# Ten seven-product quads in the attention projections, with SBUF rearranged around them: operand slots, x staging, square scratch and grouped bias/logit tiles

A Trainium2 kernel in Tile, reviewed for correctness before it was run.

## The reference

~~~python
import math
import jax
import jax.numpy as jnp
from jax import lax
import numpy as np
D_MODEL = 4096
BATCH = 1
SEQ = 256
DEPTH = 1
MIX_W = D_MODEL
HEAD_DIM = 128
ATTN_W = MIX_W // 2
CONV_W = MIX_W - ATTN_W
N_ATTN_HEADS = ATTN_W // HEAD_DIM
N_CONV_GROUPS = CONV_W // HEAD_DIM
BLOCK = 256
TOPK = 3
QCHUNK = 32
CONV_WIDTH = 3
NUM_BUCKETS = 32
MAX_DISTANCE = 128
EPS = 1e-6
PROJ_W = 4 * ATTN_W + 4 * CONV_W
kernel_name = "hymba_moba_shortconv_t5bias"
def rmsnorm(x, g):
    xf = x.astype(jnp.float32)
    y = xf * lax.rsqrt(jnp.mean(xf * xf, axis=-1, keepdims=True) + EPS)
    return (y * g.astype(jnp.float32)).astype(x.dtype)
def rel_bucket(dist):
    n = jnp.maximum(dist, 0)
    max_exact = NUM_BUCKETS // 2
    nf = jnp.maximum(n, 1).astype(jnp.float32)
    large = max_exact + (jnp.log(nf / max_exact) / math.log(MAX_DISTANCE / max_exact)
                         * (NUM_BUCKETS - max_exact)).astype(jnp.int32)
    large = jnp.minimum(large, NUM_BUCKETS - 1)
    return jnp.where(n < max_exact, n, large)
def moba_attention(q, k, v, rel_bias):
    B, S, H, Dh = q.shape
    nb = -(-S // BLOCK)
    s_pad = nb * BLOCK
    pad = ((0, 0), (0, s_pad - S), (0, 0), (0, 0))
    kp = jnp.pad(k, pad)
    vp = jnp.pad(v, pad)
    kb = kp.reshape(B, nb, BLOCK, H, Dh)
    vb = vp.reshape(B, nb, BLOCK, H, Dh)
    kmean = jnp.mean(kb.astype(jnp.float32), axis=2)
    pos = jnp.arange(S)
    qblk = pos // BLOCK
    gate = jnp.einsum('bshd,bnhd->bhsn', q.astype(jnp.float32), kmean)
    past = jnp.arange(nb)[None, :] < qblk[:, None]
    gate = jnp.where(past[None, None], gate, -jnp.inf)
    k_eff = min(TOPK, nb)
    _, sel = lax.top_k(gate, k_eff)
    valid = jnp.arange(k_eff)[None, :] < qblk[:, None]
    kbh = kb.transpose(0, 3, 1, 2, 4)
    vbh = vb.transpose(0, 3, 1, 2, 4)
    bias_tab = rel_bias.T.astype(jnp.float32)
    b_i = jnp.arange(B)[:, None, None, None]
    h_i = jnp.arange(H)[None, :, None, None]
    kin = jnp.arange(BLOCK)
    scale = Dh ** -0.5
    def chunk(c):
        start = c * QCHUNK
        qpos = start + jnp.arange(QCHUNK)
        q_c = lax.dynamic_slice_in_dim(q, start, QCHUNK, 1)
        sel_c = lax.dynamic_slice_in_dim(sel, start, QCHUNK, 2)
        val_c = lax.dynamic_slice_in_dim(valid, start, QCHUNK, 0)
        k_sel = kbh[b_i, h_i, sel_c]
        v_sel = vbh[b_i, h_i, sel_c]
        kpos = sel_c[..., None] * BLOCK + kin
        dist = qpos[None, None, :, None, None] - kpos
        bias_s = bias_tab[h_i[..., None], rel_bucket(dist)]
        l_sel = jnp.einsum('bqhd,bhqnkd->bhqnk', q_c, k_sel).astype(jnp.float32) * scale + bias_s
        l_sel = jnp.where(val_c[None, None, :, :, None], l_sel, -jnp.inf)
        own = start // BLOCK
        k_own = lax.dynamic_slice_in_dim(kp, own * BLOCK, BLOCK, 1)
        v_own = lax.dynamic_slice_in_dim(vp, own * BLOCK, BLOCK, 1)
        dist_o = qpos[:, None] - (own * BLOCK + kin)[None, :]
        bias_o = bias_tab[:, rel_bucket(dist_o)]
        l_own = jnp.einsum('bqhd,bkhd->bhqk', q_c, k_own).astype(jnp.float32) * scale + bias_o[None]
        l_own = jnp.where((dist_o >= 0)[None, None], l_own, -jnp.inf)
        logits = jnp.concatenate([l_sel.reshape(B, H, QCHUNK, k_eff * BLOCK), l_own], axis=-1)
        p = jax.nn.softmax(logits, axis=-1).astype(v.dtype)
        p_sel = p[..., :k_eff * BLOCK].reshape(B, H, QCHUNK, k_eff, BLOCK)
        p_own = p[..., k_eff * BLOCK:]
        return (jnp.einsum('bhqnk,bhqnkd->bqhd', p_sel, v_sel)
                + jnp.einsum('bhqk,bkhd->bqhd', p_own, v_own))
    out = lax.map(chunk, jnp.arange(S // QCHUNK))
    return jnp.moveaxis(out, 0, 1).reshape(B, S, H, Dh)
def short_conv(u, w):
    S = u.shape[1]
    up = jnp.pad(u, ((0, 0), (CONV_WIDTH - 1, 0), (0, 0)))
    y = up[:, 0:S] * w[0]
    for j in range(1, CONV_WIDTH):
        y = y + up[:, j:j + S] * w[j]
    return y
def setup_inputs(seed: int = 0) -> dict:
    key = jax.random.key(seed)
    ks = jax.random.split(key, 8)
    x = jax.random.normal(ks[0], (BATCH, SEQ, D_MODEL), jnp.float32)
    norm_gain = 1.0 + 0.02 * jax.random.normal(ks[1], (DEPTH, D_MODEL), jnp.float32)
    w_in = jax.random.normal(ks[2], (DEPTH, D_MODEL, PROJ_W), jnp.float32) * D_MODEL ** -0.5
    conv_w = jax.random.normal(ks[3], (DEPTH, CONV_WIDTH, CONV_W), jnp.float32) * CONV_WIDTH ** -0.5
    w_out = jax.random.normal(ks[4], (DEPTH, ATTN_W + CONV_W, D_MODEL), jnp.float32) * (ATTN_W + CONV_W) ** -0.5
    rel_bias = 0.5 * jax.random.normal(ks[5], (NUM_BUCKETS, N_ATTN_HEADS), jnp.float32)
    final_gain = 1.0 + 0.02 * jax.random.normal(ks[6], (D_MODEL,), jnp.float32)
    return {"x": x, "norm_gain": norm_gain, "w_in": w_in, "conv_w": conv_w,
            "w_out": w_out, "rel_bias": rel_bias, "final_gain": final_gain}
def reference(x, norm_gain, w_in, conv_w, w_out, rel_bias, final_gain):
    B, S, _ = x.shape
    split_at = [ATTN_W, 2 * ATTN_W, 3 * ATTN_W, 4 * ATTN_W,
                4 * ATTN_W + CONV_W, 4 * ATTN_W + 2 * CONV_W, 4 * ATTN_W + 3 * CONV_W]
    h = x
    for l in range(DEPTH):
        u = rmsnorm(h, norm_gain[l])
        proj = jnp.einsum('bsd,df->bsf', u, w_in[l])
        q, k, v, z_a, hc, b_gate, c_gate, z_c = jnp.split(proj, split_at, axis=-1)
        q = q.reshape(B, S, N_ATTN_HEADS, HEAD_DIM)
        k = k.reshape(B, S, N_ATTN_HEADS, HEAD_DIM)
        v = v.reshape(B, S, N_ATTN_HEADS, HEAD_DIM)
        attn = moba_attention(q, k, v, rel_bias).reshape(B, S, ATTN_W) * jax.nn.silu(z_a)
        conv = b_gate * short_conv(c_gate * hc, conv_w[l]) * jax.nn.silu(z_c)
        mixed = jnp.concatenate([attn, conv], axis=-1)
        h = h + jnp.einsum('bsf,fd->bsd', mixed, w_out[l])
    return rmsnorm(h, final_gain)
_drawn_inputs = setup_inputs
def setup_inputs(seed=0):
    import zlib
    import numpy as np
    out = dict(_drawn_inputs(seed))
    spreads = {}
    factors = {'norm_gain': 3.477, 'final_gain': 7.926, 'rel_bias': 5.913}
    for name, (base, spread) in spreads.items():
        noise = np.random.default_rng([zlib.crc32(name.encode()), seed]).standard_normal(out[name].shape)
        drawn = base * np.exp(spread * noise) if base else spread * noise
        out[name] = jnp.asarray(drawn.astype(out[name].dtype))
    for name, factor in factors.items():
        out[name] = (out[name] * factor).astype(out[name].dtype)
    return out
~~~

## The kernel before

This version passed the check below.

~~~python
from contextlib import ExitStack
import numpy as np
import concourse.bass as bass
import concourse.tile as tile
from concourse import mybir
from concourse._compat import with_exitstack
from concourse.masks import make_identity
F32 = mybir.dt.float32
F32R = mybir.dt.float32r
BF16 = mybir.dt.bfloat16
AF = mybir.ActivationFunctionType
ALU = mybir.AluOpType
AX = mybir.AxisListType
P = 128
S = 256
D = 4096
KT = D // P
NQ = KT // 2
H = 16
HG = 4
NDP = 4
EPS = 1e-6
SCALE = 128 ** -0.5
MASKED = -1e30
B = 512
QUAD = 4 * B
WARM = 10
PRE_FROM = 2
T1S = 8
T1_LEAD = 3
COPY = 32
T1_AT = 26
AHEAD = 2
PATS = {"7": "PSPSPSPSPSPSPSPP", "8": "PSPSSPSPSSPSPSPP", "n": "PSPSPSPSSPSPSPSP",
        "9": "PSPSSPSSPSSPSSPP", "m": "PSPSSPSPSSPSPSSP", "e": "PSPSPSPSPSPSSPPP", "f": "PSPSSPSPSSPSSPPP"}
KIND = "01999999" "99999999" "099e"
RING = 3
SLOT = 4
LO = 4
HI = 2
OUT_AT = (12, 18, 20, 26, 30, 40)
TS = (5, 7, 9, 11)
AHEAD_HI = 8
LEAD = 2
KEPT = 13
BUCKETS = 32
COPIES = 32
EDGES = [16, 19, 21, 24, 27, 31, 35, 40, 46, 52, 59, 67, 77, 87, 99, 113]
SEVEN = (0, 2, 4, 6, 8, 10, 12, 14, 11)
EIGHT = (1, 3, 5, 7, 9, 13, 15)
FIRST0 = (1, 3, 5, 7, 0, 9, 2, 8, 4, 10, 6, 12, 11, 14, 13, 15)
FIRST = (1, 3, 5, 7, 0, 9, 8, 2, 6, 4, 10, 11, 12, 13, 14, 15)
SECOND = (0, 11, 2, 4, 1, 6, 3, 8, 5, 10, 7, 12, 9, 14, 13, 15)
SWAP = {1: 2, 2: 1, 3: 5, 5: 3, 4: 6, 6: 4, 7: 8, 8: 7}
N_PAIRS = 16
PAIRS = [x for g in range(4) for x in (((0, 1), g), ((2, 3), g))]
PAIRS += [x for g in range(4) for x in (((4, 6), g), ((7, 5), g))]
def in_order(pattern, seven, eight):
    a, b = iter(seven), iter(eight)
    return tuple(next(a) if x == "S" else next(b) for x in pattern)
def of(pattern):
    n = pattern.count("S")
    return in_order(pattern, SEVEN[:n], EIGHT + SEVEN[n:]), set(SEVEN[:n])
ORDERS, SEVENS = zip(*([(FIRST0, {8, 10, 12, 14}), (SECOND, {4, 6, 8, 10, 12, 14})]
                       + [of(PATS[k]) for k in KIND[2:N_PAIRS]]
                       + [(FIRST, {8, 6, 10, 12, 14})] + [of(PATS[k]) for k in KIND[N_PAIRS + 1:]]))
BOTH = {q for q in range(NQ) for a, b in ((0, N_PAIRS), (N_PAIRS, N_PAIRS + NDP)) for p in range(a, b)
        if q in SEVENS[p] and any(q not in SEVENS[x] for x in range(p, b))}
SIZES = [8 if q in BOTH else 7 if any(q in x for x in SEVENS) else 4 for q in range(NQ)]
QUADS = [(p, i, q) for p, order in enumerate(ORDERS) for i, q in enumerate(order)]
PRE = [n for n, (p, i, q) in enumerate(QUADS) if q in SEVENS[p] and p >= PRE_FROM]
RAISE = {(1, 1): 4, (1, 3): 6, (1, 6): 0, (1, 8): 2, (1, 10): 11,
         (N_PAIRS, 6): 0, (N_PAIRS, 8): 2, (N_PAIRS, 10): 4, (N_PAIRS, 12): 11}
M_AT = {(15, 3): 1, (15, 5): 3, (15, 7): 5, (15, 8): 7, (15, 9): 0, (15, 10): 8, (15, 11): 9,
        (15, 13): 2, (15, 14): 6, (15, 15): 4, (16, 0): 10, (16, 2): 11, (16, 3): 12, (16, 5): 13,
        (16, 7): 14, (16, 9): 15}
@with_exitstack
def hymba_layer(ctx: ExitStack, tc: tile.TileContext, xT, xres, gain, w, convw, wout,
                relb, onehot, fgain, out):
    nc = tc.nc
    PSUM = bass.MemoryType.PSUM
    ps_ = ctx.enter_context(tc.tile_pool(name="ps", bufs=1, space=PSUM))
    dram = ctx.enter_context(tc.tile_pool(name="dram", bufs=1, space=bass.MemoryType.DRAM))
    const = ctx.enter_context(tc.tile_pool(name="const", bufs=1, side="left"))
    g_sb = const.tile([P, KT], F32, name="g_sb")
    ident = const.tile([P, P], F32, name="ident")
    make_identity(nc, ident)
    rT = const.tile([P, 2], F32, name="rT")
    rQ = const.tile([P, 2], F32, name="rQ")
    cw = const.tile([P, 16, 3], F32, name="cw")
    sx = const.tile([P, 2, NDP], F32, name="sx")
    ss = const.tile([P, 2, NDP + 1], F32, name="ss")
    const.tile([P, 8], F32, name="pad")
    bias_d = dram.tile([H, COPIES, 384], F32, name="bias_d")
    m_d = dram.tile([NQ, P, 4 * P], F32, name="m_d")
    kt = ctx.enter_context(tc.tile_pool(name="kt", bufs=1, side="left"))
    wp = ctx.enter_context(tc.tile_pool(name="wp", bufs=1, side="left"))
    ep = ctx.enter_context(tc.tile_pool(name="ep", bufs=1, side="left"))
    right = ExitStack()
    pool = right.enter_context(tc.tile_pool(name="attn", bufs=1, side="right"))
    cur = {"pool": pool, "p": 0}
    def bank(n):
        return ps_.tile([P, 512], F32, name=f"p{SWAP[n] if cur['p'] % 2 else n}")
    zero = pool.tile([P, 512], BF16, name="zero", tag="qk", bufs=2)
    nc.vector.memset(zero, 0.0)
    warm = bank(1)
    for _ in range(WARM):
        nc.tensor.matmul(warm, zero[:, :P], zero, start=True, stop=True)
    spare = const.tile([P, 2], F32, name="spare")
    nc.scalar.copy(spare, zero[:, :2])
    A = {}
    def g_at(q):
        return 7 if q in BOTH else 0
    def operands(q):
        A[q] = kt.tile([P, SIZES[q], 2, P], F32R, name=f"k{q}")
        return A[q]
    def sums_of(q, c):
        for dst, a, b, op in ((4, 0, 2, ALU.add), (5, 4, 1, ALU.subtract),
                              (6, 3, 5, ALU.subtract), (g_at(q), 0, 1, ALU.subtract)):
            nc.vector.tensor_tensor(c[:, dst], c[:, a], c[:, b], op)
    def parts(dst, c):
        nc.scalar.copy(dst[:, :, 0], c)
        nc.vector.tensor_tensor(dst[:, :, 1], c, dst[:, :, 0].bitcast(F32), ALU.subtract)
    def x_load(q):
        xr = pool.tile([P, 2, S], F32, name="xr", tag="pt", bufs=4)
        nc.sync.dma_start(xr, xT[q].rearrange("p (k t) -> p k t", k=2))
        return xr
    def x_scaled(q, xr):
        c = ep.tile([P, 8, P], F32, name="c", bufs=2)
        for j in range(2):
            nc.scalar.activation(c[:, 2 * j:2 * j + 2], xr[:, j].rearrange("p (a b) -> p a b", a=2),
                                 AF.Copy, scale=g_sb[:, 2 * q + j:2 * q + j + 1])
        return c
    def x_parts(q, xr):
        dst = operands(q)
        if q in SEVENS[0]:
            c = x_scaled(q, xr)
            sums_of(q, c)
            parts(dst, c[:, :SIZES[q]])
            return
        for j in range(2):
            d, xk = dst[:, 2 * j:2 * j + 2], xr[:, j].rearrange("p (a b) -> p a b", a=2)
            g = g_sb[:, 2 * q + j:2 * q + j + 1]
            nc.scalar.activation(d[:, :, 0], xk, AF.Copy, scale=g)
            nc.vector.scalar_tensor_tensor(d[:, :, 1], xk, g, d[:, :, 0].bitcast(F32),
                                           op0=ALU.mult, op1=ALU.subtract)
    def m_load(q):
        c = ep.tile([P, 8, P], F32, name="c", bufs=2)
        nc.sync.dma_start(c[:, :4], m_d[q].rearrange("p (a b) -> p a b", a=4))
        return c
    def m_parts(q, c):
        dst = operands(q)
        if q in SEVENS[N_PAIRS]:
            sums_of(q, c)
            parts(dst, c[:, :SIZES[q]])
        else:
            parts(dst[:, :4], c[:, :4])
    def made_up(q, c):
        sums_of(q, c)
        parts(A[q][:, 4:7], c[:, 4:7])
        parts(A[q][:, g_at(q):g_at(q) + 1], c[:, g_at(q):g_at(q) + 1])
    def squares(n):
        p, t = divmod(n, 2)
        xq = pool.tile([P, 2, B], F32, name="xq", tag="qk"[t]).rearrange("p n c -> p (n c)")
        nc.sync.dma_start(xq, xres[p][:, t * 2 * B:(t + 1) * 2 * B])
        nc.scalar.activation(xq, xq, AF.Square, accum_out=sx[:, t, p:p + 1])
    def rsqrt(dst, v, n):
        s = const.tile([P, n], F32, name="rs_s", tag=f"rs_s{n}")
        nc.scalar.activation(s, v, AF.Sqrt)
        nc.vector.reciprocal(dst, s)
        for i in range(n):
            nc.vector.scalar_tensor_tensor(s[:, i:i + 1], dst[:, i:i + 1], v[:, i:i + 1], s[:, i:i + 1],
                                           op0=ALU.mult, op1=ALU.add)
        nc.vector.reciprocal(dst, s)
    def token_scale():
        s2 = const.tile([P, 2], F32, name="s2x")
        nc.vector.tensor_reduce(s2, sx, axis=AX.X, op=ALU.add)
        nc.vector.tensor_scalar(s2, s2, 0.25 / D, 0.25 * EPS, op0=ALU.mult, op1=ALU.add)
        rsqrt(rT, s2, 2)
        nc.vector.tensor_scalar(rQ, rT, SCALE, None, op0=ALU.mult)
    def r_(t):
        return rT[:, t:t + 1]
    def bias_rows():
        tab = pool.tile([BUCKETS + 1, H], F32, name="tab", tag="lg", bufs=2)
        nc.vector.memset(tab, MASKED)
        nc.sync.dma_start(tab[:BUCKETS], relb)
        oh = pool.tile([BUCKETS + 1, 384], F32, name="oh", tag="bt", bufs=2)
        nc.sync.dma_start(oh, onehot)
        ps = bank(5)
        nc.tensor.matmul(ps[:H, :384], tab, oh, start=True, stop=True)
        row = pool.tile([H, 384], F32, name="row", tag="lg", bufs=2)
        nc.vector.tensor_copy(row, ps[:H, :384])
        return row
    def bias_store(row):
        nc.sync.dma_start(bias_d, row[:, None, :].to_broadcast([H, COPIES, 384]))
    V, Z, Q, K, QK, SM, PT, AM, BT, MT = [{} for _ in range(10)]
    def bias_load(h):
        if h >= H:
            return
        bt = BT[h] = pool.tile([P, 384], F32, name="bt", bufs=2)
        base = bias_d.offset + h * COPIES * 384
        for a in range(0, P, COPIES):
            for c0, c1, at in ((0, S, P - 1), (S, 384, S - 1)):
                nc.sync.dma_start(bt[a:a + COPIES, c0:c1],
                                  bass.AP(tensor=bias_d.tensor, offset=base + at - a,
                                          ap=[[383, COPIES], [1, c1 - c0]]))
    def turn(h, n):
        g, c = h // HG, (h % HG) * P
        ps = bank(n)
        for i, src in enumerate((Q, K)):
            for t in range(2):
                nc.tensor.transpose(ps[:, i * S + t * P:i * S + (t + 1) * P], src[g][:, t, c:c + P], ident)
        QK[h] = pool.tile([P, 512], F32, name="qk", bufs=2)
        nc.scalar.copy(QK[h], ps)
    def scores(h, n):
        qk, bt = QK.pop(h), BT.pop(h)
        ps = bank(n)
        nc.tensor.matmul(ps[:, :S], qk[:, P:S], qk[:, S:], start=True, stop=True)
        nc.tensor.matmul(ps[:, S:384], qk[:, :P], qk[:, S:384], start=True, stop=True)
        lg = pool.tile([P, 384], F32, name="lg", bufs=2)
        nc.vector.tensor_tensor(lg, ps[:, :384], bt, ALU.add)
        bias_load(h + 2)
        st = pool.tile([P, 6], F32, name="st", bufs=5)
        for i, (a, b) in enumerate(((0, S), (S, 384))):
            nc.vector.tensor_reduce(st[:, i:i + 1], lg[:, a:b], axis=AX.X, op=ALU.max, negate=True)
            nc.scalar.activation(lg[:, a:b], lg[:, a:b], AF.Exp, bias=st[:, i:i + 1],
                                 accum_out=st[:, 2 + i:3 + i])
        nc.vector.reciprocal(st[:, 4:6], st[:, 2:4])
        SM[h] = lg, st
    def probs(h, n):
        ps = bank(n)
        lg, st = SM[h]
        for j in range(3):
            nc.tensor.transpose(ps[:, j * P:(j + 1) * P], lg[:, j * P:(j + 1) * P], ident)
        PT[h] = pool.tile([P, 2 * S], F32, name="pt", bufs=4)[:, :384]
        nc.scalar.copy(PT[h], ps[:, :384])
    def values(h, n):
        g, c = h // HG, (h % HG) * P
        v, pt = V[g][:, :, c:c + P], PT.pop(h)
        st = SM.pop(h)[1]
        ps = bank(n)
        nc.tensor.matmul(ps[:, :P], pt[:, S:], v[:, 0], start=True, stop=True)
        nc.tensor.matmul(ps[:, P:S], pt[:, :P], v[:, 0], start=True, stop=False)
        nc.tensor.matmul(ps[:, P:S], pt[:, P:S], v[:, 1], start=False, stop=True)
        AM[h] = pool.tile([P, 2, P], F32, name="am", bufs=2)
        for t in range(2):
            nc.vector.scalar_tensor_tensor(AM[h][:, t], ps[:, t * P:(t + 1) * P], st[:, 5 - t:6 - t],
                                           Z[g][:, t, c:c + P], op0=ALU.mult, op1=ALU.mult)
    def m_tile(k):
        if k % 2 == 0:
            if k < H:
                t = ep.tile([P, 8, P], F32, name="c", bufs=2)[:, :4].rearrange("p (k a) c -> p k (a c)", k=2)
            else:
                t = cur["pool"].tile([P, 2, S], F32, name="mt", bufs=2)
            MT[k // 2] = t
        return MT[k // 2][:, k % 2]
    def m_store(k):
        if k % 2:
            nc.sync.dma_start(m_d[k // 2], MT.pop(k // 2).rearrange("p k t -> p (k t)"))
    def mixed(h, n):
        am = AM.pop(h)
        ps = bank(n)
        for t in range(2):
            nc.tensor.transpose(ps[:, t * P:(t + 1) * P], am[:, t], ident)
        nc.scalar.copy(m_tile(h), ps[:, :S])
        m_store(h)
    cv = {}
    right2 = ExitStack()
    def open_conv():
        right.close()
        cur["pool"] = right2.enter_context(tc.tile_pool(name="conv", bufs=1, side="right"))
        nc.sync.dma_start(cw, convw)
    def conv(k, n):
        j = (k % 4) * P
        s, b = cv["s"][:, :, j:j + P], cv["b"][:, :, j:j + P]
        ps = bank(n)
        for t in range(2):
            nc.tensor.transpose(ps[:, t * P:(t + 1) * P], s[:, t], ident)
        for t in range(2):
            nc.tensor.transpose(ps[:, S + t * P:S + (t + 1) * P], b[:, t], ident)
        y = cur["pool"].tile([P, S], F32, name="y", bufs=4)
        nc.scalar.activation(y, ps[:, :S], AF.Copy, scale=cw[:, k, 2:3])
        for i in (1, 2):
            nc.vector.scalar_tensor_tensor(y[:, i:], ps[:, :S - i], cw[:, k, 2 - i:3 - i], y[:, i:],
                                           op0=ALU.mult, op1=ALU.add)
        nc.vector.tensor_tensor(m_tile(16 + k), ps[:, S:], y, ALU.mult)
        m_store(16 + k)
    ENDS = ((3, 1, 1), (2, 1, 0), (4, 0, 0), (8, 0, 1))
    def early(acc):
        es = cur["es"] = ep.tile([P, 4, B], F32, name="es")
        nc.scalar.copy(es[:, 0], acc[1])
        nc.vector.tensor_tensor(es[:, 1], acc[6], es[:, 0], ALU.add)
        nc.vector.tensor_tensor(es[:, 2], acc[7], es[:, 1], ALU.add)
        nc.vector.tensor_tensor(es[:, 1::2], acc[5][:, None, :].to_broadcast([P, 2, B]), es[:, 1:3], ALU.subtract)
    def part(t, n):
        return cur["es"][:, 2 * (1 - t) + n]
    def scaled(e, r):
        nc.scalar.activation(e, e, AF.Copy, scale=r)
    def two_done(dsts, rows):
        for b_, t, n in ENDS:
            nc.vector.scalar_tensor_tensor(dsts[n][:, t], cur["acc"][b_], rows[n][:, t:t + 1], part(t, n),
                                           op0=ALU.mult, op1=ALU.add)
    def qk_end(g):
        Q[g], K[g] = (pool.tile([P, 2, B], F32, name=x) for x in "qk")
        two_done((Q[g], K[g]), (rQ, rT))
    def vz_end(g):
        V[g], Z[g] = (pool.tile([P, 2, B], F32, name=x, tag=y) for x, y in ("vq", "zk"))
        two_done((V[g], Z[g]), (rT, rT))
        nc.scalar.activation(Z[g], Z[g], AF.Silu)
    def hc_end(g):
        if g == 0:
            open_conv()
        h, s = cur["pool"].tile([P, 2, B], F32, name="ch", tag="hz"), cur["pool"].tile([P, 2, B], F32, name="s")
        cv["s"] = s
        two_done((h, s), (rT, rT))
        nc.vector.tensor_tensor(s, s, h, ALU.mult)
    def zb_end(g):
        z, b = cur["pool"].tile([P, 2, B], F32, name="cz", tag="hz"), cur["pool"].tile([P, 2, B], F32, name="b")
        cv["b"] = b
        two_done((z, b), (rT, rT))
        nc.scalar.activation(z, z, AF.Silu)
        nc.vector.tensor_tensor(b, b, z, ALU.mult)
    fin = {}
    def open_out():
        right2.close()
        fin["pool"] = ctx.enter_context(tc.tile_pool(name="fin", bufs=1, side="right"))
        fin["hg"] = fin["pool"].tile([P, 2, D], F32, name="hg")
        out_load(0)
    def out_load(p):
        nc.sync.dma_start(fin["hg"][:, :, 2 * p * B:2 * (p + 1) * B], xres[p].rearrange("p (t f) -> p t f", t=2))
    def gain_load(p):
        gf = fin["gf"] = ep.tile([P, 8, P], F32, name="c", bufs=2).rearrange("p n c -> p (n c)")
        nc.sync.dma_start(gf, bass.AP(tensor=fgain.tensor, offset=fgain.offset + p * 2 * B,
                                      ap=[[0, P], [1, 2 * B]]))
    def row_of(p, t):
        return fin["hg"][:, t, 2 * p * B:2 * (p + 1) * B]
    def pair_of(t):
        return cur["es"][:, 2 * (1 - t):2 * (2 - t)].rearrange("p n c -> p (n c)")
    def out_early(p, acc):
        early(acc)
        if p == NDP - 1:
            for t in (0, 1):
                added(p, t)
        gain_load(p)
    def out_end(p):
        for b_, t, n in ENDS:
            nc.vector.tensor_tensor(part(t, n), cur["acc"][b_], part(t, n), ALU.add)
    def added(p, t):
        nc.vector.tensor_tensor(row_of(p, t), row_of(p, t), pair_of(t), ALU.add)
    def squared(p, t):
        nc.scalar.activation(pair_of(t), row_of(p, t), AF.Square, accum_out=ss[:, t, p:p + 1])
    def gained(p, t):
        nc.vector.tensor_tensor(row_of(p, t), row_of(p, t), fin["gf"], ALU.mult)
    def last_end(t, acc_):
        n = acc_ in (3, 8)
        row = row_of(NDP - 1, t)[:, n * B:(n + 1) * B]
        nc.vector.tensor_tensor(row, cur["acc"][acc_], row, ALU.add)
        at = NDP - (acc_ in (3, 4))
        nc.scalar.activation(part(t, n), row, AF.Square, accum_out=ss[:, t, at:at + 1])
    def summed(t):
        s2 = fin["s", t] = const.tile([P, 2], F32, name="s2", bufs=2)
        nc.vector.tensor_reduce(s2[:, 1:], ss[:, t, :NDP], axis=AX.X, op=ALU.add)
        nc.vector.tensor_scalar(s2[:, 1:], s2[:, 1:], 0.25 / D, 0.25 * EPS, op0=ALU.mult, op1=ALU.add)
    def finish(t):
        s2, at = fin["s", t], NDP
        nc.vector.tensor_scalar(s2[:, :1], ss[:, t, at:at + 1], 0.25 / D, s2[:, 1:], op0=ALU.mult, op1=ALU.add)
        rf = const.tile([P, 1], F32, name="rf", bufs=2)
        rsqrt(rf, s2[:, :1], 1)
        for n, (a, b) in enumerate(((0, 512), (512, 1024), (1024, 2048), (2048, 3072), (3072, 4096))):
            row = fin["hg"][:, t, a:b]
            if n == 2:
                nc.scalar.activation(row, row, AF.Copy, scale=rf)
            elif n == 4:
                nc.vector.scalar_tensor_tensor(row, row, rf, fin["gf"], op0=ALU.mult, op1=ALU.mult)
            else:
                nc.vector.tensor_scalar(row, row, rf, None, op0=ALU.mult)
            nc.sync.dma_start(out[t * P:(t + 1) * P, a:b], row)
    quads = QUADS
    raws, xrs, halves, sums, kept_at = {}, {}, {}, {}, []
    t1_d = [dram.tile([COPY, P * B // COPY], F32, name=f"t1_{j}") for j in range(T1S)]
    t1s, t1_next = {}, [0]
    def source(n):
        return w[n] if n < w.shape[0] else wout[n - w.shape[0]]
    def parted(n):
        flat = source(n).rearrange("p c -> (p c)")
        return flat[:P * B].rearrange("(a c) -> a c", a=COPY), flat[P * B:].rearrange("(p c) -> p c", p=P)
    def by_rows(t1):
        return t1.rearrange("a (r c) -> (a r) c", c=B)
    def first_sum(n):
        t1 = t1s[n] = t1_d[PRE.index(n) % T1S]
        b12, rest = parted(n)
        nc.sync.dma_start(t1, b12)
        nc.gpsimd.dma_start(by_rows(t1), rest[:, :B], accum_op=ALU.add)
    def load(n):
        if n >= len(quads):
            return
        p, i, q = quads[n]
        raw = raws[n] = wp.tile([P, QUAD], F32, name="raw", bufs=AHEAD + 1)
        src = source(n)
        if p == 0:
            if i == 0:
                nc.scalar.dma_start(g_sb, gain)
                xr = xrs[q] = pool.tile([P, 2, S], F32, name="xr", tag="pt", bufs=4)
                nc.scalar.dma_start(xr[:, 1], xT[q][:, S:])
            else:
                xrs[q] = x_load(q)
        if n < LEAD:
            for j in range(4):
                nc.sync.dma_start(raw[:, j * B:(j + 1) * B], src[:, j * B:(j + 1) * B])
                if n == 0 and j == 0:
                    nc.sync.dma_start(xrs[q][:, 0], xT[q][:, :S])
        elif n in PRE:
            nc.sync.dma_start(raw[:, :B], by_rows(t1s.pop(n)))
            last = nc.sync.dma_start(raw[:, B:], parted(n)[1])
        else:
            last = nc.sync.dma_start(raw, src)
        if n >= T1_AT and len(t1s) < T1_LEAD and t1_next[0] < len(PRE):
            with tc.issue_after(last.ins):
                first_sum(PRE[t1_next[0]])
            t1_next[0] += 1
    def units_of(n):
        p, i, q = quads[n]
        if q in SEVENS[p]:
            return [(n, "raw", 0, (((4, 5),), ((1, 1),), ((6, 3),), ((3, 2),))),
                    (n, "sum", 0, (((5, 6),), ((g_at(q), 7),), ((2, 4),)))]
        a, b = (((1, 3), (0, 8)), ((1, 2), (0, 4))), (((3, 3), (2, 8)), ((3, 2), (2, 4)))
        if n < LEAD or p == N_PAIRS + NDP - 1 and i >= KEPT:
            return [(n, "raw", 0, a), (n, "raw", 2, b)]
        return [(n, "raw", 0, a + b)]
    units = [u for n in range(len(quads)) for u in units_of(n)]
    def split(u):
        n, kind, at, products = units[u]
        first = u == 0 or units[u - 1][0] != n
        p, i, q = quads[n]
        if first:
            load(n + AHEAD)
            if p == 0:
                x_parts(q, xrs.pop(q))
            if q in SEVENS[p]:
                raw = raws[n].rearrange("p (b c) -> p b c", b=4)
                k = sum(x in SEVENS[p] for x in ORDERS[p][:i])
                if k % 2 and N_PAIRS <= p < N_PAIRS + NDP - 1:
                    t = fin["hg"][:, 0, D - 3 * B:].rearrange("p (b c) -> p b c", b=3)
                else:
                    t = (cur["pool"] if k % 2 and p < N_PAIRS else wp).tile([P, 3, B], F32, name="sum")
                sums[n] = t
                if n not in PRE:
                    nc.vector.tensor_tensor(raw[:, 0], raw[:, 0], raw[:, 1], ALU.add)
                nc.vector.tensor_tensor(t[:, 0], raw[:, 0], raw[:, 2], ALU.subtract)
                nc.vector.tensor_tensor(t[:, 1:], raw[:, 1::2], t[:, :1].to_broadcast([P, 2, B]), ALU.subtract)
        src = raws[n] if kind == "raw" else sums[n].rearrange("p b c -> p (b c)")
        m = len(products) * B
        src = src[:, at * B:at * B + m]
        if p == N_PAIRS + NDP - 1 and i >= KEPT:
            spot = ORDERS[p][2 * len(kept_at):]
            kept_at.append(u)
            hi, lo = (kt.tile([P, SIZES[k], 2, P], F32R, name=f"k{k}")
                      .rearrange("p n h c -> p (n h c)") for k in spot[:2])
        else:
            hi = wp.tile([P, SLOT * B], F32R, name="hi", bufs=RING)
            lo = wp.tile([P, SLOT * B], F32R, name="lo", bufs=RING)
        step = B if n < LEAD else m if m < 4 * B else LO * B
        for a in range(0, m, step):
            half = step if step < 2 * HI * B else HI * B
            for b in range(a, a + step, half):
                nc.scalar.copy(hi[:, b:b + half], src[:, b:b + half])
            c = slice(a, a + step)
            nc.vector.tensor_tensor(lo[:, c], src[:, c], hi[:, c].bitcast(F32), ALU.subtract)
        halves[u] = hi, lo
    def tasks_of(p):
        t = {}
        def put(at, f, *a):
            t.setdefault(at, []).append((f, a))
        if p < 8 and p % 2:
            for at, f, j, n in ((4, turn, 0, 1), (5, turn, 1, 6), (7, scores, 0, 7), (8, scores, 1, 5),
                                (9, turn, 2, 1), (11, probs, 0, 6), (12, turn, 3, 7), (13, scores, 2, 5),
                                (14, probs, 1, 1), (15, scores, 3, 6)):
                put(at, f, p // 2 * HG + j, n)
        elif 2 <= p <= 8:
            for j, (at, banks) in enumerate(zip(((4, 8), (6, 10), (8, 12), (11, 14)),
                                                ((1, 7), (6, 1), (5, 5), (7, 6)))):
                for f, a_, n in zip((values, mixed), at, banks):
                    put(a_, f, (p - 2) // 2 * HG + j, n)
        elif p == N_PAIRS + 1:
            put(8, root_table)
        elif p in (10, 12, 14):
            for j in range(4):
                put(4 + 3 * j, conv, (p - 10) // 2 * 4 + j, (7, 5, 1, 6)[j])
        return t
    def heads_of(p):
        if p <= 8 and p % 2 == 0 and p:
            return {6: [(probs, (p // 2 * HG - 2, 1))], 7: [(probs, (p // 2 * HG - 1, 6))]}
        if p == N_PAIRS:
            t = {9 + 4 * j: [(conv, (12 + j, (1, 6, 7, 5)[j]))] for j in range(4)}
            t[23] = [(open_out, ())]
            return t
        if p > N_PAIRS:
            return {OUT_AT[j]: [(f, (p - N_PAIRS - 1, t))] for j, (f, t) in
                    enumerate((f, t) for f in (added, squared, gained) for t in (1, 0))}
        return {}
    def root_table():
        nc.scalar.activation(spare[:, :1], cur["es"][:, 0, :1], AF.Square)
        nc.scalar.activation(spare[:, 1:], spare[:, :1], AF.Sqrt)
    ENDERS = ([x for g in range(4) for x in ((qk_end, g), (vz_end, g))]
              + [x for g in range(4) for x in ((hc_end, g), (zb_end, g))])
    m_order = list(M_AT.values())
    m_raw = {}
    acc = {}
    for n in range(AHEAD):
        load(n)
    split(0)
    split(1)
    last_seven = [max(i for i, q in enumerate(o) if q in SEVENS[p]) for p, o in enumerate(ORDERS)]
    plan = {}
    for u, (n, kind, at, products) in enumerate(units):
        for pr in products:
            for a_, b_ in pr:
                plan.setdefault((quads[n][0], b_), []).append((u, a_))
    first_of = {pb: x[0] for pb, x in plan.items()}
    last_of = {pb: x[-1] for pb, x in plan.items()}
    def block(u, hi, lo, b0, a_, b_, what="hl"):
        p, i, q = quads[units[u][0]]
        h_, l_ = hi[:, b0 * B:(b0 + 1) * B], lo[:, b0 * B:(b0 + 1) * B]
        s0, s1 = first_of[p, b_] == (u, a_), last_of[p, b_] == (u, a_)
        if s0 and "h" in what:
            acc[b_] = bank(b_)
        a, b = A[q][:, a_, 0], A[q][:, a_, 1]
        if "h" in what:
            nc.tensor.matmul(acc[b_], a, h_, start=s0, stop=False)
            nc.tensor.matmul(acc[b_], b, h_, start=False, stop=False)
        if "l" in what:
            nc.tensor.matmul(acc[b_], a, l_, start=False, stop=s1)
    behind, tasks, kept, raised = None, {}, [], {}
    for u, (n, kind, at, products) in enumerate(units):
        p, i, q = quads[n]
        cur["p"] = p
        start_of_quad = u == 0 or units[u - 1][0] != n
        end_of_quad = u + 1 == len(units) or units[u + 1][0] != n
        early_now = end_of_quad and i == last_seven[p]
        if u + 2 < len(units) and not early_now:
            split(u + 2)
        if start_of_quad and i == 0:
            behind, tasks = 0, heads_of(p)
            if p > N_PAIRS and p != N_PAIRS + NDP - 2:
                out_load(p - N_PAIRS)
        hi, lo = halves.pop(u)
        late = u in kept_at
        if late:
            kept.append((u, hi, lo, products))
        todo = [(b0, a_, b_) for b0, pr in enumerate(products) for a_, b_ in pr
                if not (late and b_ in (3, 2))]
        g = AHEAD_HI if len(products) > 2 and not late else 1
        for j0 in range(0, len(todo), g):
            for x in todo[j0:j0 + g] if g > 1 else ():
                block(u, hi, lo, *x, what="h")
            for x in todo[j0:j0 + g]:
                block(u, hi, lo, *x, what="l" if g > 1 else "hl")
                if behind is not None:
                    behind += 1
                    for f, args in tasks.pop(behind, []):
                        f(*args)
        if not end_of_quad:
            continue
        if p == 0:
            if 4 <= i < 4 + 2 * NDP:
                squares(i - 4)
            if i == 0:
                row = bias_rows()
            if i == 12:
                token_scale()
        if p == 1 and i in (0, 4, 5):
            if i:
                bias_load(i - 4)
            else:
                bias_store(row)
        if i == last_seven[p]:
            assert not tasks
            behind, tasks = 0, tasks_of(p)
            if p < N_PAIRS:
                early(acc)
                rows = (rQ if p < 8 and p % 2 == 0 else rT, rT)
                for j, (_, t, c) in enumerate(ENDS):
                    tasks.setdefault(TS[j] if i < NQ - 2 else 4 + j, []).append((scaled, (part(t, c), rows[c][:, t:t + 1])))
            else:
                out_early(p - N_PAIRS, acc)
            split(u + 2)
        if (p, i) == (N_PAIRS + NDP - 2, NQ - 1):
            out_load(NDP - 2)
        if (p, i) in M_AT:
            if not m_raw:
                m_raw[M_AT[p, i]] = m_load(M_AT[p, i])
            at = m_order.pop(0)
            assert at == M_AT[p, i]
            m_parts(at, m_raw.pop(at))
            if m_order:
                m_raw[m_order[0]] = m_load(m_order[0])
        if (p, i + 1) in RAISE:
            q = RAISE[p, i + 1]
            raised[q] = x_load(q) if p < N_PAIRS else m_load(q)
        if (p, i) in RAISE:
            q = RAISE[p, i]
            made_up(q, x_scaled(q, raised.pop(q)) if p < N_PAIRS else raised.pop(q))
        if i == NQ - 1:
            assert not tasks, (p, tasks)
            cur["acc"] = dict(acc)
            if p < N_PAIRS:
                ENDERS[p][0](ENDERS[p][1])
            elif p < N_PAIRS + NDP - 1:
                out_end(p - N_PAIRS)
    last_end(0, 4)
    summed(0)
    last_end(0, 8)
    finish(0)
    for acc_ in (3, 2):
        for u, hi, lo, products in kept:
            for b0, pr in enumerate(products):
                for a_, b_ in pr:
                    if b_ == acc_:
                        block(u, hi, lo, b0, a_, b_)
        last_end(1, acc_)
        if acc_ == 3:
            summed(1)
    finish(1)
_OUTS = [((S, D), "float32")]
def _layout(x, norm_gain, w_in, conv_w, w_out, rel_bias, final_gain):
    def blocks(src, p, c1, c2):
        b1, b2 = src[:, :, c1:c1 + B], src[:, :, c2:c2 + B]
        made = []
        for i, q in enumerate(ORDERS[p]):
            first, rest = b2[2 * q], np.concatenate((b1[2 * q], b2[2 * q + 1], b1[2 * q + 1]), axis=1)
            if NQ * p + i in PRE:
                made.append(np.concatenate((first.reshape(-1), rest.reshape(-1))).reshape(P, QUAD))
            else:
                made.append(np.concatenate((first, rest), axis=1))
        return made
    w = w_in[0].reshape(KT, P, 4 * 4096)
    w_quads = []
    for p, ((c1, c2), g) in enumerate(PAIRS):
        w_quads += blocks(w, p, c1 * 2048 + g * B, c2 * 2048 + g * B)
    w_quads = np.stack(w_quads)
    wo = w_out[0].reshape(KT, P, D)
    wo_quads = []
    for p in range(NDP):
        wo_quads += blocks(wo, N_PAIRS + p, 2 * p * B, (2 * p + 1) * B)
    wo_quads = np.stack(wo_quads)
    dist = 255 - np.arange(384)
    bucket = np.where(dist < 0, BUCKETS,
                      np.where(dist < 16, dist, 15 + np.searchsorted(EDGES, dist, side="right")))
    onehot = (bucket[None, :] == np.arange(BUCKETS + 1)[:, None]).astype(np.float32)
    return {
        "xT": x[0].T.reshape(NQ, 2, P, S).transpose(0, 2, 1, 3).reshape(NQ, P, 2 * S),
        "xres": x[0].reshape(2, P, NDP, 2 * B).transpose(2, 1, 0, 3).reshape(NDP, P, 4 * B),
        "gain": norm_gain[0].reshape(KT, P).T,
        "w": w_quads,
        "convw": conv_w[0].reshape(3, 16, P).transpose(2, 1, 0),
        "wout": wo_quads,
        "relb": rel_bias,
        "onehot": onehot,
        "fgain": final_gain,
    }
def kernel(**inputs):
    import concourse.bacc as _bacc
    from concourse.bass_utils import run_bass_kernel_spmd as _run
    laid = _layout(**{k: np.asarray(v) for k, v in inputs.items()})
    nc = _bacc.Bacc("TRN2", target_bir_lowering=False, num_devices=1,
                    dynamic_dma_scratch_size=1024)
    arrays, args = {}, []
    for name, a in laid.items():
        a = np.ascontiguousarray(a)
        arrays[f"in_{name}_dram"] = a
        args.append(nc.dram_tensor(f"in_{name}_dram", a.shape, mybir.dt.from_np(a.dtype),
                                   kind="ExternalInput").ap())
    for i, (shape, dtype) in enumerate(_OUTS):
        dt = mybir.dt.from_np(np.dtype(dtype))
        args.append(nc.dram_tensor(f"out_{i}_dram", shape, dt, kind="ExternalOutput").ap())
    with tile.TileContext(nc) as tc:
        hymba_layer(tc, *args)
    r = _run(nc, [arrays], core_ids=[0])
    return r.results[0]["out_0_dram"][None]
~~~

## The change

Column pairs 2 to 9 move to a pattern with ten seven-product quads out of sixteen, so quad 9 also saves a product there and drops back to eight products from pair 10. Operand slots are re-budgeted: only quad 9 keeps both slot 0 and the extra difference in slot 7, while quads 14 and 11 have slot 0 rebuilt from `m_d` in the last output pair. The space is paid for by staging x in the `q`/`k` tags, squaring in `es`, and shrinking `pt`. Bias for four heads loads into one tile, and the logits and their exponentials are then formed in place in it.

~~~diff
--- before.py
+++ after.py
@@ -31,10 +31,11 @@
 COPY = 32
 T1_AT = 26
 AHEAD = 2
 PATS = {"7": "PSPSPSPSPSPSPSPP", "8": "PSPSSPSPSSPSPSPP", "n": "PSPSPSPSSPSPSPSP",
-        "9": "PSPSSPSSPSSPSSPP", "m": "PSPSSPSPSSPSPSSP", "e": "PSPSPSPSPSPSSPPP", "f": "PSPSSPSPSSPSSPPP"}
-KIND = "01999999" "99999999" "099e"
+        "9": "PSPSSPSSPSSPSSPP", "m": "PSPSSPSPSSPSPSSP", "e": "PSPSPSPSPSPSSPPP", "f": "PSPSSPSPSSPSSPPP",
+        "t": "PSSPSSSPSSPSSSPP"}
+KIND = "01tttttt" "tt999999" "099e"
 RING = 3
 SLOT = 4
 LO = 4
 HI = 2
@@ -45,9 +46,9 @@
 KEPT = 13
 BUCKETS = 32
 COPIES = 32
 EDGES = [16, 19, 21, 24, 27, 31, 35, 40, 46, 52, 59, 67, 77, 87, 99, 113]
-SEVEN = (0, 2, 4, 6, 8, 10, 12, 14, 11)
+SEVEN = (0, 2, 4, 6, 8, 10, 12, 14, 11, 9)
 EIGHT = (1, 3, 5, 7, 9, 13, 15)
 FIRST0 = (1, 3, 5, 7, 0, 9, 2, 8, 4, 10, 6, 12, 11, 14, 13, 15)
 FIRST = (1, 3, 5, 7, 0, 9, 8, 2, 6, 4, 10, 11, 12, 13, 14, 15)
 SECOND = (0, 11, 2, 4, 1, 6, 3, 8, 5, 10, 7, 12, 9, 14, 13, 15)
@@ -58,19 +59,24 @@
 def in_order(pattern, seven, eight):
     a, b = iter(seven), iter(eight)
     return tuple(next(a) if x == "S" else next(b) for x in pattern)
 def of(pattern):
-    n = pattern.count("S")
-    return in_order(pattern, SEVEN[:n], EIGHT + SEVEN[n:]), set(SEVEN[:n])
+    seven = SEVEN[:pattern.count("S")]
+    eight = dict.fromkeys(EIGHT + SEVEN[len(seven):])
+    return in_order(pattern, seven, [q for q in eight if q not in seven]), set(seven)
 ORDERS, SEVENS = zip(*([(FIRST0, {8, 10, 12, 14}), (SECOND, {4, 6, 8, 10, 12, 14})]
                        + [of(PATS[k]) for k in KIND[2:N_PAIRS]]
                        + [(FIRST, {8, 6, 10, 12, 14})] + [of(PATS[k]) for k in KIND[N_PAIRS + 1:]]))
-BOTH = {q for q in range(NQ) for a, b in ((0, N_PAIRS), (N_PAIRS, N_PAIRS + NDP)) for p in range(a, b)
-        if q in SEVENS[p] and any(q not in SEVENS[x] for x in range(p, b))}
+BOTH = {q for q in range(NQ) for p in range(N_PAIRS)
+        if q in SEVENS[p] and any(q not in SEVENS[x] for x in range(p, N_PAIRS))}
+LAST = N_PAIRS + NDP - 1
+BACK = dict(zip(((LAST, 2), (LAST, 6)), (q for q in ORDERS[LAST] if q in SEVENS[LAST - 1] - SEVENS[LAST] - BOTH)))
+assert set(BACK.values()) | BOTH >= {q for p in range(N_PAIRS, LAST) for q in SEVENS[p] - SEVENS[LAST]}
+assert all(q in SEVENS[x] for q in BACK.values() for x in range(N_PAIRS + 1, LAST))
 SIZES = [8 if q in BOTH else 7 if any(q in x for x in SEVENS) else 4 for q in range(NQ)]
 QUADS = [(p, i, q) for p, order in enumerate(ORDERS) for i, q in enumerate(order)]
 PRE = [n for n, (p, i, q) in enumerate(QUADS) if q in SEVENS[p] and p >= PRE_FROM]
-RAISE = {(1, 1): 4, (1, 3): 6, (1, 6): 0, (1, 8): 2, (1, 10): 11,
+RAISE = {(1, 1): 4, (1, 3): 6, (1, 6): 0, (1, 8): 2, (1, 10): 11, (1, 12): 9,
          (N_PAIRS, 6): 0, (N_PAIRS, 8): 2, (N_PAIRS, 10): 4, (N_PAIRS, 12): 11}
 M_AT = {(15, 3): 1, (15, 5): 3, (15, 7): 5, (15, 8): 7, (15, 9): 0, (15, 10): 8, (15, 11): 9,
         (15, 13): 2, (15, 14): 6, (15, 15): 4, (16, 0): 10, (16, 2): 11, (16, 3): 12, (16, 5): 13,
         (16, 7): 14, (16, 9): 15}
@@ -120,12 +126,25 @@
             nc.vector.tensor_tensor(c[:, dst], c[:, a], c[:, b], op)
     def parts(dst, c):
         nc.scalar.copy(dst[:, :, 0], c)
         nc.vector.tensor_tensor(dst[:, :, 1], c, dst[:, :, 0].bitcast(F32), ALU.subtract)
-    def x_load(q):
-        xr = pool.tile([P, 2, S], F32, name="xr", tag="pt", bufs=4)
+    def x_tile(i):
+        if i % 2 == 0:
+            cur["xr"] = pool.tile([P, 2, 2, S], F32, name="xr", tag="qk"[i // 2 % 2])
+        return cur["xr"][:, i % 2]
+    def x_load(i, q):
+        xr = x_tile(i)
         nc.sync.dma_start(xr, xT[q].rearrange("p (k t) -> p k t", k=2))
         return xr
+    def x_again(q):
+        c = ep.tile([P, 8, P], F32, name="c", bufs=2)
+        nc.sync.dma_start(c[:, :4], xT[q].rearrange("p (a b) -> p a b", a=4))
+        return c
+    def scale_again(q, c):
+        for j in range(2):
+            x = c[:, 2 * j:2 * j + 2]
+            nc.scalar.activation(x, x, AF.Copy, scale=g_sb[:, 2 * q + j:2 * q + j + 1])
+        return c
     def x_scaled(q, xr):
         c = ep.tile([P, 8, P], F32, name="c", bufs=2)
         for j in range(2):
             nc.scalar.activation(c[:, 2 * j:2 * j + 2], xr[:, j].rearrange("p (a b) -> p a b", a=2),
@@ -160,9 +179,11 @@
         parts(A[q][:, 4:7], c[:, 4:7])
         parts(A[q][:, g_at(q):g_at(q) + 1], c[:, g_at(q):g_at(q) + 1])
     def squares(n):
         p, t = divmod(n, 2)
-        xq = pool.tile([P, 2, B], F32, name="xq", tag="qk"[t]).rearrange("p n c -> p (n c)")
+        if n == 0:
+            cur["xq"] = ep.tile([P, 4, B], F32, name="es")
+        xq = cur["xq"][:, 2 * t:2 * t + 2].rearrange("p n c -> p (n c)")
         nc.sync.dma_start(xq, xres[p][:, t * 2 * B:(t + 1) * 2 * B])
         nc.scalar.activation(xq, xq, AF.Square, accum_out=sx[:, t, p:p + 1])
     def rsqrt(dst, v, n):
         s = const.tile([P, n], F32, name="rs_s", tag=f"rs_s{n}")
@@ -180,31 +201,29 @@
         nc.vector.tensor_scalar(rQ, rT, SCALE, None, op0=ALU.mult)
     def r_(t):
         return rT[:, t:t + 1]
     def bias_rows():
-        tab = pool.tile([BUCKETS + 1, H], F32, name="tab", tag="lg", bufs=2)
+        tab = pool.tile([BUCKETS + 1, H], F32, name="tab", tag="pt", bufs=4)
         nc.vector.memset(tab, MASKED)
         nc.sync.dma_start(tab[:BUCKETS], relb)
-        oh = pool.tile([BUCKETS + 1, 384], F32, name="oh", tag="bt", bufs=2)
+        oh = pool.tile([BUCKETS + 1, 384], F32, name="oh", tag="pt", bufs=4)
         nc.sync.dma_start(oh, onehot)
         ps = bank(5)
         nc.tensor.matmul(ps[:H, :384], tab, oh, start=True, stop=True)
-        row = pool.tile([H, 384], F32, name="row", tag="lg", bufs=2)
+        row = pool.tile([H, 384], F32, name="row", tag="pt", bufs=4)
         nc.vector.tensor_copy(row, ps[:H, :384])
         return row
     def bias_store(row):
         nc.sync.dma_start(bias_d, row[:, None, :].to_broadcast([H, COPIES, 384]))
     V, Z, Q, K, QK, SM, PT, AM, BT, MT = [{} for _ in range(10)]
-    def bias_load(h):
-        if h >= H:
-            return
-        bt = BT[h] = pool.tile([P, 384], F32, name="bt", bufs=2)
-        base = bias_d.offset + h * COPIES * 384
-        for a in range(0, P, COPIES):
-            for c0, c1, at in ((0, S, P - 1), (S, 384, S - 1)):
-                nc.sync.dma_start(bt[a:a + COPIES, c0:c1],
-                                  bass.AP(tensor=bias_d.tensor, offset=base + at - a,
-                                          ap=[[383, COPIES], [1, c1 - c0]]))
+    def bias_load(g, n):
+        if n == 0:
+            BT[g] = pool.tile([P, HG, 384], F32, name="bt")
+        a, (c0, c1, at) = n // 2 * COPIES, ((0, S, P - 1), (S, 384, S - 1))[n % 2]
+        nc.sync.dma_start(BT[g][a:a + COPIES, :, c0:c1],
+                          bass.AP(tensor=bias_d.tensor,
+                                  offset=bias_d.offset + g * HG * COPIES * 384 + at - a,
+                                  ap=[[383, COPIES], [COPIES * 384, HG], [1, c1 - c0]]))
     def turn(h, n):
         g, c = h // HG, (h % HG) * P
         ps = bank(n)
         for i, src in enumerate((Q, K)):
@@ -212,28 +231,26 @@
                 nc.tensor.transpose(ps[:, i * S + t * P:i * S + (t + 1) * P], src[g][:, t, c:c + P], ident)
         QK[h] = pool.tile([P, 512], F32, name="qk", bufs=2)
         nc.scalar.copy(QK[h], ps)
     def scores(h, n):
-        qk, bt = QK.pop(h), BT.pop(h)
+        qk, lg = QK.pop(h), BT[h // HG][:, h % HG]
         ps = bank(n)
         nc.tensor.matmul(ps[:, :S], qk[:, P:S], qk[:, S:], start=True, stop=True)
         nc.tensor.matmul(ps[:, S:384], qk[:, :P], qk[:, S:384], start=True, stop=True)
-        lg = pool.tile([P, 384], F32, name="lg", bufs=2)
-        nc.vector.tensor_tensor(lg, ps[:, :384], bt, ALU.add)
-        bias_load(h + 2)
+        nc.vector.tensor_tensor(lg, ps[:, :384], lg, ALU.add)
         st = pool.tile([P, 6], F32, name="st", bufs=5)
         for i, (a, b) in enumerate(((0, S), (S, 384))):
             nc.vector.tensor_reduce(st[:, i:i + 1], lg[:, a:b], axis=AX.X, op=ALU.max, negate=True)
             nc.scalar.activation(lg[:, a:b], lg[:, a:b], AF.Exp, bias=st[:, i:i + 1],
                                  accum_out=st[:, 2 + i:3 + i])
-        nc.vector.reciprocal(st[:, 4:6], st[:, 2:4])
         SM[h] = lg, st
     def probs(h, n):
         ps = bank(n)
         lg, st = SM[h]
+        nc.vector.reciprocal(st[:, 4:6], st[:, 2:4])
         for j in range(3):
             nc.tensor.transpose(ps[:, j * P:(j + 1) * P], lg[:, j * P:(j + 1) * P], ident)
-        PT[h] = pool.tile([P, 2 * S], F32, name="pt", bufs=4)[:, :384]
+        PT[h] = pool.tile([P, 384], F32, name="pt", bufs=4)
         nc.scalar.copy(PT[h], ps[:, :384])
     def values(h, n):
         g, c = h // HG, (h % HG) * P
         v, pt = V[g][:, :, c:c + P], PT.pop(h)
@@ -399,12 +416,12 @@
         src = source(n)
         if p == 0:
             if i == 0:
                 nc.scalar.dma_start(g_sb, gain)
-                xr = xrs[q] = pool.tile([P, 2, S], F32, name="xr", tag="pt", bufs=4)
+                xr = xrs[q] = x_tile(i)
                 nc.scalar.dma_start(xr[:, 1], xT[q][:, S:])
             else:
-                xrs[q] = x_load(q)
+                xrs[q] = x_load(i, q)
         if n < LEAD:
             for j in range(4):
                 nc.sync.dma_start(raw[:, j * B:(j + 1) * B], src[:, j * B:(j + 1) * B])
                 if n == 0 and j == 0:
@@ -567,13 +584,12 @@
             if i == 0:
                 row = bias_rows()
             if i == 12:
                 token_scale()
-        if p == 1 and i in (0, 4, 5):
-            if i:
-                bias_load(i - 4)
-            else:
-                bias_store(row)
+        if (p, i) == (1, 0):
+            bias_store(row)
+        if p in (1, 2, 4, 6) and 4 <= i < 12:
+            bias_load(p // 2, i - 4)
         if i == last_seven[p]:
             assert not tasks
             behind, tasks = 0, tasks_of(p)
             if p < N_PAIRS:
@@ -595,12 +611,16 @@
             if m_order:
                 m_raw[m_order[0]] = m_load(m_order[0])
         if (p, i + 1) in RAISE:
             q = RAISE[p, i + 1]
-            raised[q] = x_load(q) if p < N_PAIRS else m_load(q)
+            raised[q] = x_again(q) if p < N_PAIRS else m_load(q)
         if (p, i) in RAISE:
             q = RAISE[p, i]
-            made_up(q, x_scaled(q, raised.pop(q)) if p < N_PAIRS else raised.pop(q))
+            made_up(q, scale_again(q, raised.pop(q)) if p < N_PAIRS else raised.pop(q))
+        if (p, i + 1) in BACK:
+            raised[BACK[p, i + 1]] = m_load(BACK[p, i + 1])
+        if (p, i) in BACK:
+            parts(A[BACK[p, i]][:, :1], raised.pop(BACK[p, i])[:, :1])
         if i == NQ - 1:
             assert not tasks, (p, tasks)
             cur["acc"] = dict(acc)
             if p < N_PAIRS:
~~~

## The check

The check is the build for the chip, then a run in the instruction-level simulator with its race detector on. The run must end, and the outputs must be finite and agree with the reference within bounds. The ways it can end:

A. it passes
B. a data race: two accesses to the same memory (SBUF, PSUM or DRAM) that nothing orders, a PSUM bank conflict among them
C. a semaphore race: a wait that different increments can meet, or an increment or clear that is not ordered with a wait and can change what the wait sees
D. deadlock or hang: instructions wait on each other for ever, whether the build finds the cycle, the simulator stops, or the run times out
E. NaN or inf turns up in an output or on the way
F. wrong values: finite, but they differ from the reference by more than the check allows
G. a read of memory that was never written or still holds another tile's data, or an access out of bounds
H. the build refuses the kernel: no space, an operand or instruction that the hardware rules do not allow, or a check of the builder such as low-precision accumulation
I. the chip stops the program with an error

## The review, before the run

**SBUF space.** This is the tightest budget.
- `SIZES` summed to 93 slots: 8 each for 14 and 11, seven 7s, seven 4s. It now sums to 95: 8 for quad 9, nine 7s, six 4s. At 1 KiB per slot, `kt` grows by 2048 B.
- The attention pool was qk 4096 + pt 8192 + q 4096 + k 4096 + lg 3072 + bt 3072 + st 160 + am 2048 + sum 6144 = 34976 B.
- It is now qk 4096 + pt 6144 + q 4096 + k 4096 + bt 6144 + st 160 + am 2048 + sum 6144 = 32928 B. The net change is zero.
- `fin` needs 32768 B beside the larger left side, 160 B less than the attention pool. The convolution pool is smaller still.

**Patterns.** "t" has ten S and six P. `eight` drops quad 9, leaving 1, 3, 5, 7, 13, 15. "9" and "e" keep their old orders, because the duplicate 9 collapses in `dict.fromkeys`. The last S of "t" is at i = 13, as in "9", so 16 products still follow for tasks ending at 15.

**Slot 0.**
- `BOTH` is {9}. Quad 9 is raised at (1, 12) with its difference in slot 7, so slots 0 to 3 survive for pairs 10 to 15.
- Quad 11 is used with eight products at (1, 1) and (16, 11). Its raises, which overwrite slot 0, come later at (1, 10) and (16, 12).
- Quad 14 is a seven in every pair 0 to 18.
- `ORDERS[19]` is 1,0,3,2,5,4,7,6,9,8,13,10,12,15,14,11, so `BACK` = {(19,2): 14, (19,6): 11}. Both rebuilds precede i = 14 and 15. The kept tiles reuse only the first twelve quads of that order, so `k14` and `k11` stay intact.

**`c` tag, two slots.** In pair 19, `gf` from pair 18 is held until `gained(2, 0)` at count 40. Counts run 8, 15, 23, 30, 38, 45, so that falls inside i = 5. The load for quad 11 is emitted at the end of (19, 5). Even strict rotation has no cycle. In pair 1, each `x_again` tile is consumed one quad later.

**x staging.** Tile i takes tag q or k alternately and holds two quads. `load(4)` is emitted in the split of quad 2, after `x_parts` of quads 0 and 1, so the slot is free. The same holds for each later even load. `Q[0]`/`K[0]` are written at the end of pair 0, after the last `x_parts`.

**Squares.** The single `es` tile is used in two halves. The last square is at i = 11, before `token_scale` at 12 and `early` at 13.

**Bias tile, one slot.**
- Eight loads at i = 4 to 11 cover four partition groups by two column ranges for all four heads.
- Group 0 loads in pair 1, before the scores that follow i = 13.
- The last reads of group g are `probs` at counts 6 and 7 of the next even pair, inside i = 0. The next group's first write is at the end of i = 4.
- The source AP matches the old per-head address plus 12288 per head. Its highest element is 147456 + 127 + 11873 + 36864 + 255 = 196575, below 196608.
- Of the pair in `SM[h]`, `values` reads only `st`. The reciprocal, now in `probs`, still precedes it, and five `st` slots cover four live heads.

**DRAM first sums.** Each S load pops one `t1` and issues one, so the lead stays 3 through runs of three S. The ring of eight is ample, and `_layout` uses the same `PRE`.

**`sum`, `hi`, `lo`, `raw`.** Parity alternation gives the third consecutive S the first one's `sum` slot, after that unit's split was emitted. At the 8→9 boundary, the lookahead reaches only k = 0, which lives in `wp`, before the pool changes.

**PSUM.** Bank timing at the pair edges is unchanged, since both patterns begin P, S and end S, P, P.

**Numerics.** One more quad goes through sums and differences, with the same three-term split. The extra rounding is slight.

Least trusted place: slot 0 of quads 14 and 11 through `BACK` and the shared `c` slots. The counts close it.

A 90%, B 1%, C 1%, D 2%, E 0.5%, F 2.5%, G 1%, H 1.5%, I 0.5%.

Forecast: A.

## The result

The version passed the check. It also gave the right result on a Trainium2 chip.

## An earlier try

An earlier version of this change gave wrong values:

~~~text
output 0 (1, 256, 4096): relative error 1.366e+00 (under 2e-2 is asked for); farthest at (0, 223, 3112): 30.472557067871094 for -22.736419677734375
~~~

From that version to this one:

~~~diff
--- before.py
+++ after.py
@@ -48,7 +48,7 @@
 COPIES = 32
 EDGES = [16, 19, 21, 24, 27, 31, 35, 40, 46, 52, 59, 67, 77, 87, 99, 113]
 SEVEN = (0, 2, 4, 6, 8, 10, 12, 14, 11, 9)
-EIGHT = (1, 3, 5, 7, 13, 15)
+EIGHT = (1, 3, 5, 7, 9, 13, 15)
 FIRST0 = (1, 3, 5, 7, 0, 9, 2, 8, 4, 10, 6, 12, 11, 14, 13, 15)
 FIRST = (1, 3, 5, 7, 0, 9, 8, 2, 6, 4, 10, 11, 12, 13, 14, 15)
 SECOND = (0, 11, 2, 4, 1, 6, 3, 8, 5, 10, 7, 12, 9, 14, 13, 15)
@@ -60,8 +60,9 @@
     a, b = iter(seven), iter(eight)
     return tuple(next(a) if x == "S" else next(b) for x in pattern)
 def of(pattern):
-    n = pattern.count("S")
-    return in_order(pattern, SEVEN[:n], EIGHT + SEVEN[n:]), set(SEVEN[:n])
+    seven = SEVEN[:pattern.count("S")]
+    eight = dict.fromkeys(EIGHT + SEVEN[len(seven):])
+    return in_order(pattern, seven, [q for q in eight if q not in seven]), set(seven)
 ORDERS, SEVENS = zip(*([(FIRST0, {8, 10, 12, 14}), (SECOND, {4, 6, 8, 10, 12, 14})]
                        + [of(PATS[k]) for k in KIND[2:N_PAIRS]]
                        + [(FIRST, {8, 6, 10, 12, 14})] + [of(PATS[k]) for k in KIND[N_PAIRS + 1:]]))
@@ -201,29 +202,27 @@
     def r_(t):
         return rT[:, t:t + 1]
     def bias_rows():
-        tab = pool.tile([BUCKETS + 1, H], F32, name="tab", tag="lg", bufs=2)
+        tab = pool.tile([BUCKETS + 1, H], F32, name="tab", tag="pt", bufs=4)
         nc.vector.memset(tab, MASKED)
         nc.sync.dma_start(tab[:BUCKETS], relb)
-        oh = pool.tile([BUCKETS + 1, 384], F32, name="oh", tag="bt", bufs=2)
+        oh = pool.tile([BUCKETS + 1, 384], F32, name="oh", tag="pt", bufs=4)
         nc.sync.dma_start(oh, onehot)
         ps = bank(5)
         nc.tensor.matmul(ps[:H, :384], tab, oh, start=True, stop=True)
-        row = pool.tile([H, 384], F32, name="row", tag="lg", bufs=2)
+        row = pool.tile([H, 384], F32, name="row", tag="pt", bufs=4)
         nc.vector.tensor_copy(row, ps[:H, :384])
         return row
     def bias_store(row):
         nc.sync.dma_start(bias_d, row[:, None, :].to_broadcast([H, COPIES, 384]))
     V, Z, Q, K, QK, SM, PT, AM, BT, MT = [{} for _ in range(10)]
-    def bias_load(h):
-        if h >= H:
-            return
-        bt = BT[h] = pool.tile([P, 384], F32, name="bt", bufs=2)
-        base = bias_d.offset + h * COPIES * 384
-        for a in range(0, P, COPIES):
-            for c0, c1, at in ((0, S, P - 1), (S, 384, S - 1)):
-                nc.sync.dma_start(bt[a:a + COPIES, c0:c1],
-                                  bass.AP(tensor=bias_d.tensor, offset=base + at - a,
-                                          ap=[[383, COPIES], [1, c1 - c0]]))
+    def bias_load(g, n):
+        if n == 0:
+            BT[g] = pool.tile([P, HG, 384], F32, name="bt")
+        a, (c0, c1, at) = n // 2 * COPIES, ((0, S, P - 1), (S, 384, S - 1))[n % 2]
+        nc.sync.dma_start(BT[g][a:a + COPIES, :, c0:c1],
+                          bass.AP(tensor=bias_d.tensor,
+                                  offset=bias_d.offset + g * HG * COPIES * 384 + at - a,
+                                  ap=[[383, COPIES], [COPIES * 384, HG], [1, c1 - c0]]))
     def turn(h, n):
         g, c = h // HG, (h % HG) * P
         ps = bank(n)
@@ -233,23 +232,21 @@
         QK[h] = pool.tile([P, 512], F32, name="qk", bufs=2)
         nc.scalar.copy(QK[h], ps)
     def scores(h, n):
-        qk, bt = QK.pop(h), BT.pop(h)
+        qk, lg = QK.pop(h), BT[h // HG][:, h % HG]
         ps = bank(n)
         nc.tensor.matmul(ps[:, :S], qk[:, P:S], qk[:, S:], start=True, stop=True)
         nc.tensor.matmul(ps[:, S:384], qk[:, :P], qk[:, S:384], start=True, stop=True)
-        lg = pool.tile([P, 384], F32, name="lg", bufs=2)
-        nc.vector.tensor_tensor(lg, ps[:, :384], bt, ALU.add)
-        bias_load(h + 2)
+        nc.vector.tensor_tensor(lg, ps[:, :384], lg, ALU.add)
         st = pool.tile([P, 6], F32, name="st", bufs=5)
         for i, (a, b) in enumerate(((0, S), (S, 384))):
             nc.vector.tensor_reduce(st[:, i:i + 1], lg[:, a:b], axis=AX.X, op=ALU.max, negate=True)
             nc.scalar.activation(lg[:, a:b], lg[:, a:b], AF.Exp, bias=st[:, i:i + 1],
                                  accum_out=st[:, 2 + i:3 + i])
-        nc.vector.reciprocal(st[:, 4:6], st[:, 2:4])
         SM[h] = lg, st
     def probs(h, n):
         ps = bank(n)
         lg, st = SM[h]
+        nc.vector.reciprocal(st[:, 4:6], st[:, 2:4])
         for j in range(3):
             nc.tensor.transpose(ps[:, j * P:(j + 1) * P], lg[:, j * P:(j + 1) * P], ident)
         PT[h] = pool.tile([P, 384], F32, name="pt", bufs=4)
@@ -588,11 +585,10 @@
                 row = bias_rows()
             if i == 12:
                 token_scale()
-        if p == 1 and i in (0, 4, 5):
-            if i:
-                bias_load(i - 4)
-            else:
-                bias_store(row)
+        if (p, i) == (1, 0):
+            bias_store(row)
+        if p in (1, 2, 4, 6) and 4 <= i < 12:
+            bias_load(p // 2, i - 4)
         if i == last_seven[p]:
             assert not tasks
             behind, tasks = 0, tasks_of(p)
~~~

## Why

**The quad order against `M_AT`.** The earlier try and the code together point here. `M_AT` is written by hand and fixes after which quad of pairs 15 and 16 each operand tile is refilled with mixed activations. One entry is `(15, 11): 9`.

In this version pair 15 has pattern "9", `PSPSSPSSPSSPSSPP`. Its P places take 1, 3, 5, 7, 9, 13, 15, so `ORDERS[15]` is 1, 0, 3, 2, 4, 5, 6, 8, 7, 10, 12, 9, 14, 11, 13, 15. Quad 9 is multiplied at i = 11, and `m_parts(9, ...)` is emitted after that. The old tile is finished with.

The earlier try had `EIGHT = (1, 3, 5, 7, 13, 15)` and filled the P places with `EIGHT + SEVEN[n:]`. For nine S that gives 1, 3, 5, 7, 13, 15, 9. Quad 13 stood at i = 11 and quad 9 at i = 15. At the end of i = 11 `operands(9)` still replaced `A[9]`, so the product at i = 15 took mixed activations for x.

Nothing but the comparison with the reference could object to that. Quad 9 is not in `SEVENS[16]`, so `m_parts` writes slots 0 to 3, exactly those that an eight-product quad reads. Every byte was written and ordered, and the numbers were finite. `PAIRS[15]` is `((7, 5), 3)`, so the damage fell on z_c and b_gate of convolution channels 1536 to 2047. These feed `conv` and, through the output product, every output column. That agrees with finite values and a relative error of 1.366e+00.

The cure is that `EIGHT` keeps 9 in its old place. The second 9, which `SEVEN` adds behind all the others, is dropped by `dict.fromkeys`, and for "t" the filter `q not in seven` takes 9 out of the P places. "9" and "e" then give the same orders as in the kernel before. The line `assert at == M_AT[p, i]` did not catch the slip, since it compares the table with a list made from the same table.

**Slot 0 of the operand tiles.** `BOTH` is {9}, and quad 9 puts its extra difference in slot 7 at (1, 12), leaving slots 0 to 3 for pairs 10 to 15. Quads 14 and 11 lose slot 0 to the difference. `BACK` rewrites it from `m_d` at (19, 2) and (19, 6), before their use at i = 14 and 15. Without it, the products of those quads that take slot 0, with weight blocks 0 and 1, would use a difference, which is again finite and wrong (not run). The two new asserts check which quads come back, not the positions in `BACK`.

**The bias tile.** `BT[g]` has one slot. `probs` reads the last logits of a group at counts 6 and 7 of the next even pair, inside i = 0. `bias_load` starts a new tile at the end of i = 4, after those readers in code order, so Tile can make it wait for them. `values` reads `PT`, `st`, `V` and `Z`, not the bias tile. Starting the loads before those `probs` would put the waiter ahead of its holder in code order (not run).

**Staged x.** A `q` or `k` tile holds two quads. The load that reuses it is emitted only after both earlier quads have gone through `x_parts`.

**Space.** `kt` grows by 2048 B and the attention pool shrinks by the same.

**What is not settled.** The earlier try differs in two areas: the quad order and the bias tiles. No run separates them. Its bias code, however, is that of the passing kernel before, while its order contradicts `M_AT` by count.

## On a chip

A run on a Trainium2 chip gave the right result, so the main doubt is closed for that run. By the Trainium skill's "DMA: Bandwidth & Descriptors", a write that lands on the same bytes between an accumulating DMA's read of them and its own write is lost. `first_sum` therefore rests on Tile waiting for the plain store before `nc.gpsimd.dma_start(..., accum_op=ALU.add)`, which the code leaves to Tile and one good run does not prove for every timing.

## The review in hindsight

The forecast was right. The step that decided it is the line that "9" and "e" "keep their old orders, because the duplicate 9 collapses in `dict.fromkeys`": with the orders unchanged, every hand-written position in the later pairs stays true.

There is one real gap. The review never names `M_AT` and does not say what depends on that order. It traces `RAISE`, `BACK` and `BOTH` by position, but not the entry `(15, 11): 9`, and a reader cannot learn from it why a moved quad 9 would be harmful. The place called least trusted, slot 0 of 14 and 11 through `BACK` and the shared `c` slots, was already partly fenced: two asserts check which quads come back, though not the positions or the `c` slots. `M_AT`, whose positions no assert compares with the orders, was the better choice, and it is where the earlier try broke by the code's count. Setting `ORDERS[15]` beside `M_AT` would have settled that entry in one line.

## What to carry to other kernels

When a change reorders work, or edits the lists from which an order is made, print the resulting order for every phase and lay each hand-written table of positions beside it. A tile refilled one use too early, with every slot written and every access ordered, can give finite wrong numbers; in the earlier try it was the comparison with the reference that reported a failure. An assert that compares a table with a list made from it does not check the positions: compare the table with the order that it depends on.
